# A change to a kernel

A Trainium2 kernel in Tile. Each change is traced through the code before it is run; then its result is given, and at the end why.

## The inputs

From the reference program:

~~~python
D_MODEL = 1024
BATCH = 1
SEQ = 256
DEPTH = 2
PL_DIM = 256
EPS = 1e-6
A_WIDTH = 512
A_GROUPS = 8
CONV_W = 3
SB_HEADS = 8
SB_HEAD_DIM = 64
SB_WIDTH = SB_HEADS * SB_HEAD_DIM
Q_BLOCK = 128
IN_EVEN = 3 * A_WIDTH + 3 * SB_WIDTH
MIX_EVEN = A_WIDTH + SB_WIDTH
C_WIDTH = 2048
C_GROUPS = 8
C_GROUP_DIM = C_WIDTH // C_GROUPS
CHUNK = 128
N_GROUPS = 4
EXP_PER_GROUP = 8
N_EXPERTS = N_GROUPS * EXP_PER_GROUP
TOP_K = 2
D_EXPERT = 256
N_EVEN = (DEPTH + 1) // 2
N_ODD = DEPTH // 2
kernel_name = "hybrid_conv_stickbreak_gmlp_hmoe"
_drawn_inputs = setup_inputs
def setup_inputs(seed: int = 0) -> dict:
    key = jax.random.key(seed)
    ks = jax.random.split(key, 24)
    D = D_MODEL
    return {
        "x": _nrm(ks[0], (BATCH, SEQ, D), 1.0),
        "p": _nrm(ks[1], (DEPTH, BATCH, SEQ, PL_DIM), 1.0),
        "norm_mix": _gain(ks[2], (DEPTH, D)),
        "norm_ffn": _gain(ks[3], (DEPTH, D)),
        "norm_pl": _gain(ks[4], (DEPTH, D)),
        "final_norm": _gain(ks[5], (D,)),
        "w_in_even": _nrm(ks[6], (N_EVEN, D, IN_EVEN), D ** -0.5),
        "conv_w_even": _nrm(ks[7], (N_EVEN, CONV_W, A_WIDTH), CONV_W ** -0.5),
        "w_out_even": _nrm(ks[8], (N_EVEN, MIX_EVEN, D), MIX_EVEN ** -0.5),
        "w_in_odd": _nrm(ks[9], (N_ODD, D, 2 * C_WIDTH), D ** -0.5),
        "g_v_odd": _gain(ks[10], (N_ODD, C_WIDTH)),
        "w_s_odd": _nrm(ks[11], (N_ODD, C_GROUPS, CHUNK, CHUNK), CHUNK ** -0.5),
        "b_s_odd": 1.0 + _nrm(ks[12], (N_ODD, C_GROUPS, CHUNK), 0.02),
        "w_out_odd": _nrm(ks[13], (N_ODD, C_WIDTH, D), C_WIDTH ** -0.5),
        "router_c": _nrm(ks[14], (DEPTH, D, N_GROUPS), D ** -0.5),
        "router_c_b": _nrm(ks[15], (DEPTH, N_GROUPS), 0.01),
        "router_f": _nrm(ks[16], (DEPTH, D, N_EXPERTS), D ** -0.5),
        "router_f_b": _nrm(ks[17], (DEPTH, N_EXPERTS), 0.01),
        "moe_w1": _nrm(ks[18], (DEPTH, N_EXPERTS, D, D_EXPERT), D ** -0.5),
        "moe_w3": _nrm(ks[19], (DEPTH, N_EXPERTS, D, D_EXPERT), D ** -0.5),
        "moe_w2": _nrm(ks[20], (DEPTH, N_EXPERTS, D_EXPERT, D), D_EXPERT ** -0.5),
        "w_pe": _nrm(ks[21], (DEPTH, PL_DIM, D), PL_DIM ** -0.5),
        "w_pg": _nrm(ks[22], (DEPTH, D, D), D ** -0.5),
    }
def setup_inputs(seed=0):
    import zlib
    import numpy as np
    out = dict(_drawn_inputs(seed))
    spreads = {}
    factors = {'norm_pl': 34.405,
     'final_norm': 7.271,
     'g_v_odd': 25.588,
     'b_s_odd': 17.959,
     'router_c_b': 24.66,
     'router_f_b': 3.669}
    for name, (base, spread) in spreads.items():
        noise = np.random.default_rng([zlib.crc32(name.encode()), seed]).standard_normal(out[name].shape)
        drawn = base * np.exp(spread * noise) if base else spread * noise
        out[name] = __import__('jax').numpy.asarray(drawn.astype(out[name].dtype))
    for name, factor in factors.items():
        out[name] = (out[name] * factor).astype(out[name].dtype)
    return out
~~~

## The kernel

This version passes the check below. Parts that the changes do not touch are left out, as marked.

~~~python
from contextlib import ExitStack
import concourse.bass as bass
import concourse.tile as tile
from concourse import mybir
from concourse.bass import ds
F32 = mybir.dt.float32
F32R = mybir.dt.float32r
BF16 = mybir.dt.bfloat16
I32 = mybir.dt.int32
AF = mybir.ActivationFunctionType
ALU = mybir.AluOpType
AX = mybir.AxisListType
P = 128
T = 256
D = 1024
KD = 8
EPS = 1e-6
NG = 4
EPG = 8
NE = 32
DE = 256
# ... lines 22 to 33 stand in the diff
         router_c, router_c_b, router_f, router_f_b,
# ... lines 35 to 40 stand in the diff
    bigp = ctx.enter_context(tc.tile_pool(name="bigp", bufs=BIG_BUFS))
    ap_ = ctx.enter_context(tc.tile_pool(name="actp", bufs=2))
    sp_ = ctx.enter_context(tc.tile_pool(name="smallp", bufs=2))
    pp = ctx.enter_context(tc.tile_pool(name="pp", bufs=2, space=bass.MemoryType.PSUM))
    def f(a):
        return a.bitcast(F32)
    def psum(name, tag="mm", dt=F32):
        n = 1024 if tag == "y" else 512
        return pp.tile([P, n], dt, name=name, tag=tag)
    def big(name, shape, dt=F32):
        return bigp.tile(shape, dt, name=name, tag="big")
# ... lines 52 to 55 left out
    def act(name, shape, dt=F32):
        return ap_.tile(shape, dt, name=name, tag=act_tag.get(name, name))
    def small(name, shape, dt=F32):
        return sp_.tile(shape, dt, name=name, tag=name)
    loads, units = [], []
    pos = {"load": 0, "split": 0, "take": 0}
    raws = {}
    def add_load(srcs, b):
        loads.append((srcs, b))
        return len(loads) - 1
    def add_chunk(src, b, eng="a", parts=1):
# ... lines 67 to 75 left out
    def emit_loads(upto):
        while pos["load"] < min(upto, len(loads)):
            i = pos["load"]
            srcs, b = loads[i]
            raw = rawp.tile([P, 2048], F32, name="raw", tag="raw")
            rv = raw.rearrange("p (a b) -> p a b", b=b)
            for src, o in srcs:
                nc.sync.dma_start(rv[:, o:o + src.shape[1], :], src)
            raws[i] = rv
            pos["load"] += 1
    done = {}
    def emit_split(i):
        b, pieces, eng = units[i]
        emit_loads(max(pc[0] for pc in pieces) + 1)
        wh = whp.tile([P, 2048], F32R, name="wh", tag="wh", bufs=WH_BUFS)
        wl = whp.tile([P, 2048], F32R, name="wl", tag="wl", bufs=WL_BUFS)
        wh = wh.rearrange("p (a b) -> p a b", b=b)
        wl = wl.rearrange("p (a b) -> p a b", b=b)
        for li, rs, ds_, cs in pieces:
            src = raws[li][:, rs, :]
# ... lines 96 to 100 left out
        done[i] = (wh, wl)
    def take():
        i = pos["take"]
        pos["take"] += 1
# ... lines 105 to 112 stand in the diff
    def row_chunks(w, c0, **kw):
        v = w[:, c0:c0 + 512].rearrange("(k p) n -> p k n", p=P)
        for k0 in (0, 4):
            add_chunk(v[:, k0:k0 + 4, :], 512, **kw)
    def out_chunk(w, kt, **kw):
        add_chunk(w.rearrange("(k p) n -> p k n", p=P)[:, kt:kt + 2, :], D, **kw)
    def moe_units(li):
        def w13(w, e):
            return add_load([(w[li, e].rearrange("(p k) n -> p k n", k=KD), 0)], DE)
        def half(l1, l3, k0):
            s = slice(k0, k0 + 4)
# ... lines 124 to 129 stand in the diff
                half(l1, l3, 0)
# ... lines 131 to 155 stand in the diff
    for b in range(4):
        row_chunks(w_in_odd[0], 2048 + 512 * b)
# ... lines 158 to 165 stand in the diff
        nc.tensor.matmul(ps, xl, wh, start=False, stop=False)
        nc.tensor.matmul(ps, xh, wl, start=False, stop=stop)
    h = cp.tile([P, 2, D], F32, name="h")
    def gain(row, eng=None):
        g = cp.tile([P, D], F32, name="grow", tag="grow", bufs=GROW_BUFS)
        (eng or nc.gpsimd).dma_start(g, row.to_broadcast([P, D]))
        return g
    nc.sync.dma_start(h[:, 0], x[0, 0:P, :])
    g_mix0 = gain(norm_mix[0:1, :], nc.sync)
# ... lines 175 to 182 left out
    ident = cp.tile([P, P], F32, name="ident")
    nc.vector.tensor_scalar(ident, jp, 0.0, None, op0=ALU.is_equal)
# ... lines 185 to 202 left out
    slots = cp.tile([P, NG, P], F32, name="slots")
    nc.gpsimd.iota(slots, pattern=[[256, NG], [1, P]], base=0, channel_multiplier=0,
                   allow_small_or_imprecise_dtypes=True)
# ... lines 206 to 214 left out
    gv_c = 12
    def make_cols():
        tpc = psum("tpc", "tp")
        nc.tensor.transpose(tpc[:, 0:28], rows, ident[0:28, 0:28])
# ... lines 219 to 226 stand in the diff
        return wr, br
    class Norm:
        def __init__(self, g):
            self.ss = small("ss", [P, 2, 2])
# ... lines 231 to 252 stand in the diff
            rb = act("rbc", [P, T])
            nc.vector.tensor_copy(rb, ps[:, 0:T])
            return rb
    def rstd_of(a, b):
# ... lines 257 to 261 left out
    def turn(norm, tt, n, hi, lo):
        tp = psum("tp", "tp")
        for j in range(4):
            k = 4 * n + j
            nc.tensor.transpose(tp[:, j * P:(j + 1) * P], norm.hg[:, tt, k * P:(k + 1) * P], ident)
        tv = tp.rearrange("p (k t) -> p k t", t=P)
        dh = hi[:, 4 * n:4 * n + 4, tt * P:(tt + 1) * P]
        nc.scalar.copy(dh, tv)
        nc.vector.tensor_tensor(lo[:, 4 * n:4 * n + 4, tt * P:(tt + 1) * P], tv, f(dh),
                                op=ALU.subtract)
    def proj_cols(xH, xL):
        wh, wl = take()
        ps = psum("pc")
        for c in range(2):
            o = ps[:, c * T:(c + 1) * T]
            s = slice(c * P, (c + 1) * P)
            for k in range(KD):
                nc.tensor.matmul(o, wh[:, k, s], xH[:, k, :], start=(k == 0), stop=False)
                nc.tensor.matmul(o, wh[:, k, s], xL[:, k, :], start=False, stop=False)
                nc.tensor.matmul(o, wl[:, k, s], xH[:, k, :], start=False, stop=(k == KD - 1))
        return ps.rearrange("p (c t) -> p c t", t=T)
    def proj_rows(xH, xL, tag="mm"):
        pss = [psum("pr", tag) for _ in range(2)]
        for i in range(2):
            wh, wl = take()
            for tt in range(2):
                s = slice(tt * P, (tt + 1) * P)
                for k in range(4):
                    kk = 4 * i + k
# ... lines 291 to 297 stand in the diff
            for n in range(2):
                c = slice(n * 512, (n + 1) * 512)
# ... lines 300 to 313 stand in the diff
        xH = big("xTH", [P, KD, T], F32R)
# ... lines 315 to 322 stand in the diff
        ps = proj_cols(xH, xL)
        rb = norm.rows()
        nc.vector.scalar_tensor_tensor(qk[:, 0, 0:2, :], ps, 0.125, bt(rb), op0=ALU.mult,
                                       op1=ALU.mult)
        ps = proj_cols(xH, xL)
        nc.vector.scalar_tensor_tensor(qk[:, 0, 2:4, :], ps, 0.125, bt(rb), op0=ALU.mult,
                                       op1=ALU.mult)
        rb2 = act("rbc", [P, T])
        nc.vector.tensor_tensor(rb2, rb, rb, op=ALU.mult)
        for i in range(2):
# ... lines 333 to 338 stand in the diff
        yH = big("yH", [P, 8, T], F32R)
        yL = big("yL", [P, 8, T], F32R)
        zs, sps, aTs = {}, {}, {}
        def att_z(hp):
# ... lines 343 to 362 left out
        def att_sum(hp):
            z, sp = zs[hp], sps[hp]
            for i in range(2):
                nc.tensor.matmul(z[:, i, 0:256], negtri, sp[:, i, 0:256], start=False, stop=True,
                                 skip_group_check=True)
                nc.tensor.matmul(z[:, i, 128:256], negones, sp[:, i, 256:384], start=False,
                                 stop=True, skip_group_check=True)
                nc.tensor.matmul(z[:, i, 256:384], negtri, sp[:, i, 256:384], start=False,
                                 stop=True, skip_group_check=True)
            nc.scalar.activation(sp, z[:, :, 0:384], AF.Exp)
            aTs[hp] = sp
        def att_av(hp):
            aT = aTs[hp]
            yb = psum("yb", "tp").rearrange("p (i t) -> p i t", t=T)
            for i in range(2):
                vs = slice(hp * P, (hp + 1) * P)
                nc.tensor.matmul(yb[:, i, :], v[:, 0, vs], aT[:, i, 0:256], start=True, stop=True)
                nc.tensor.matmul(yb[:, i, 128:256], v[:, 1, vs], aT[:, i, 256:384], start=False,
                                 stop=True, skip_group_check=True)
            for i in range(2):
                rr = slice(i * 64, (i + 1) * 64)
# ... lines 384 to 402 stand in the diff
            acc = act("hs", [P, 2, T])
            for c in range(2):
                j = 2 * i + c
                nc.vector.tensor_scalar(acc[:, c], zc[:, c, 0:T], cols[:, j:j + 1], None,
                                        op0=ALU.mult)
                for w in (1, 2):
                    nc.vector.scalar_tensor_tensor(acc[:, c], zc[:, c, w:T + w],
# ... lines 410 to 428 stand in the diff
        v = [big("v0", [P, 4, 512]), big("v1", [P, 4, 512])]
        ssp = small("ssp", [P, 2, 4])
        for b in range(4):
            pss = proj_rows(xH, xL)
            if b == 0:
# ... lines 434 to 439 stand in the diff
                sq = act("junk", [P, 512], BF16)
                nc.vector.scalar_tensor_tensor(sq, v[tt][:, b, :], 1.0 / 2048, v[tt][:, b, :],
                                               op0=ALU.mult, op1=ALU.mult,
                                               accum_out=ssp[:, tt, b:b + 1])
# ... lines 444 to 449 left out
        ss = small("ssv", [P, 2, 2])
        nc.vector.tensor_tensor(ss, ssp[:, :, 0:2], ssp[:, :, 2:4], op=ALU.add)
        rv = rstd_of(ss[:, :, 0], ss[:, :, 1])
        wms = big("wms", [P, 2, 8, P])
        for c in range(2):
# ... lines 455 to 460 stand in the diff
            for j in range(2):
                dt = 2 * i + j
                for c in range(2):
                    vs = slice((dt % 4) * P, (dt % 4) * P + P)
# ... lines 465 to 467 left out
            for j in range(2):
                dt = 2 * i + j
                bb = b_bc[:, i, :].unsqueeze(1).to_broadcast([P, 2, P])
                nc.vector.scalar_tensor_tensor(
                    gt[:, j, :].rearrange("p (c t) -> p c t", t=P),
                    gps[:, j, :].rearrange("p (c t) -> p c t", t=P),
                    cols[:, gv_c + dt:gv_c + 1 + dt], bb, op0=ALU.mult, op1=ALU.add)
            nc.vector.tensor_tensor(gt, gt, u, op=ALU.mult)
            yH = act("yH", [P, 2, T], F32R)
# ... lines 477 to 490 stand in the diff
        for tt in range(2):
            tp = psum("tp", "tp")
            for k in range(2):
                nc.tensor.transpose(tp[:, k * P:(k + 1) * P], ptok[:, tt, k::2], ident)
            tv = tp[:, 0:256].rearrange("p (k t) -> p k t", t=P)
            dh = pH[:, :, tt * P:(tt + 1) * P]
# ... lines 497 to 521 stand in the diff
        for tt in range(2):
            o = lps[:, tt * 64:tt * 64 + 36]
            for k in range(KD):
                nc.tensor.matmul(o, hT[:, k, tt * P:(tt + 1) * P], wr[:, k, :], start=(k == 0),
# ... lines 526 to 531 stand in the diff
            m = small(tagp + "m", [P, 2])
            nc.vector.tensor_reduce(m, vals, axis=AX.X, op=ALU.max)
            eq = small(tagp + "e", [P, 2, n])
            nc.vector.tensor_tensor(eq, vals, bc(m, n), op=ALU.is_equal)
# ... lines 536 to 546 left out
        rps = psum("rps", "mm")
# ... lines 548 to 553 left out
        nc.tensor.matmul(rps[:, 8:12], ones_b, Gb[:, 1, :], start=False, stop=True)
        rsel = small("rsel", [P, 2, NG])
        nc.vector.tensor_tensor(rsel, rps[:, 0:8].rearrange("p (a b) -> p a b", b=NG), G,
                                op=ALU.mult)
# ... lines 558 to 577 stand in the diff
            else:
                nc.scalar.copy(dh[:, k0:k0 + 4, :], pv)
# ... lines 580 to 591 stand in the diff
        zc = small("zcs", [P, 2])
        nc.vector.tensor_reduce(zc, ec, axis=AX.X, op=ALU.add)
        pr = small("pr", [P, 2, NG, EPG])
        nc.vector.tensor_tensor(pr, lg[:, :, NG:36].rearrange("p a (g e) -> p a g e", e=EPG),
# ... lines 596 to 598 left out
        m1, E1 = first_max(lsel, EPG, "f1")
# ... lines 600 to 603 left out
        nc.vector.tensor_tensor(lsel, lsel, bc(m1, EPG), op=ALU.subtract)
# ... lines 605 to 611 left out
        nc.vector.tensor_tensor(rz, rz, r, op=ALU.mult)
        nc.vector.tensor_tensor(lsel, lsel, bc(rz, EPG), op=ALU.mult)
        comb = cp.tile([P, 2, NG * EPG + 1], F32, name="comb", tag="comb")
        nc.vector.tensor_tensor(comb[:, :, 0:NE].rearrange("p a (g e) -> p a g e", e=EPG),
# ... lines 616 to 623 stand in the diff
        nc.vector.tensor_copy(cmi, cmax)
        nc.vector.tensor_tensor(rsel, gbase, G, op=ALU.mult)
        kov = small("kov", [P, 2])
        nc.vector.tensor_reduce(kov, rsel, axis=AX.X, op=ALU.add)
        nc.vector.scalar_tensor_tensor(kov, key, -128.0, kov, op0=ALU.add, op1=ALU.subtract)
        def slot_rows(S, gi, name):
            n = EPG if gi is not None else NE
            c0 = EPG * gi if gi is not None else 0
# ... lines 632 to 641 stand in the diff
            nc.scalar.copy(st, ps[:, 128:128 + T])
            return gt, st
        def scatter(st, oH, oL, tt, n):
            s = slice(tt * P, (tt + 1) * P)
            c = slice(n * 512, (n + 1) * 512)
            ps = psum("sc", "tp")
# ... lines 648 to 664 stand in the diff
            nc.scalar.activation(sl, hps[e][:, 0:DE], AF.Silu, scale=gts[:, EPG:EPG + 1])
            he = act("he", [P, DE])
            nc.vector.scalar_tensor_tensor(he, sl, gts[:, e % EPG:e % EPG + 1],
                                           hps[e][:, DE:2 * DE], op0=ALU.mult, op1=ALU.mult)
            return he
        def turn_hidden(he):
            tp = psum("htp", "tp")
            for j in range(2):
                nc.tensor.transpose(tp[:, j * P:(j + 1) * P], he[:, j::2], ident)
            gH = act("gH", [P, 2, P], F32R)
            gL = act("gL", [P, 2, P], F32R)
            tv = tp[:, 0:256].rearrange("p (j t) -> p j t", t=P)
# ... lines 677 to 683 stand in the diff
            wh, wl = take()
            for n in range(2):
                c = slice(n * 512, (n + 1) * 512)
# ... lines 687 to 710 stand in the diff
                for tt in range(2):
                    extra.append(lambda tt=tt, n=n: scatter(st, o[:, 0], o[:, 1], tt, n))
# ... lines 713 to 738 stand in the diff
                    nc.vector.scalar_tensor_tensor(he, sl, gts[:, ds(ei, 1)], hp[:, DE:2 * DE],
                                                   op0=ALU.mult, op1=ALU.mult)
                    tp = psum("htp", "tp")
                    for j in range(2):
# ... lines 743 to 797 stand in the diff
            for tt in range(2):
                gt = act("gt", [P, 512])
                nc.scalar.activation(gt, pss[tt], AF.Sigmoid, scale=r[:, tt:tt + 1])
# ... lines 801 to 807 stand in the diff
        t = act("ptok", [P, 2, 256])
        nc.gpsimd.dma_start(t, p[li, 0].rearrange("(a t) d -> t a d", t=P))
        return t
    def dump():
        for tt in range(2):
            nc.scalar.dma_start(out[0, tt * P:(tt + 1) * P, :], h[:, tt])
        ctx.close()
# ... lines 815 to 833 stand in the diff
    w_sT, b_bc = wsb[:, 0], wsb[:, 1]
    w_raw = big("w_raw", [P, 8, P])
    nc.gpsimd.dma_start(w_raw, w_s_odd[0].rearrange("g t s -> t g s"))
    nc.gpsimd.dma_start(b_bc.rearrange("p g t -> p (g t)"),
                        b_s_odd.rearrange("o g t -> o (g t)").to_broadcast([P, 1024]))
    r1 = router_operands(1)
    p1 = load_p(1)
    def make_w_sT():
        for g0 in (0, 4):
            tp = psum("wtp", "tp")
            for k in range(4):
# ... lines 845 to 858 stand in the diff
                                op0=ALU.mult)
        nc.sync.dma_start(out[0, tt * P:(tt + 1) * P, :], norm.hg[:, tt])
    ctx.close()
# ... lines 862 to 864 left out
def kernel(**inputs):
# ... lines 866 to 870 left out
    for name in _INS:
        a = np.ascontiguousarray(inputs[name])
        arrays[f"in_{name}_dram"] = a
        args.append(nc.dram_tensor(f"in_{name}_dram", a.shape, mybir.dt.from_np(a.dtype),
                                   kind="ExternalInput").ap())
    args.append(nc.dram_tensor("out_0_dram", (1, T, D), F32, kind="ExternalOutput").ap())
# ... lines 877 to 880 left out
~~~

## The check

Each version is built for the chip and then run in the instruction-level simulator with its race detector on. The run must end, and the outputs must be finite and agree with the reference within bounds. A version can fail by a data race, a semaphore race, a deadlock, NaN or inf, wrong values, a read of memory that it has not written, or a refusal by the build. The simulator fills memory that was never written with NaN and refuses most reads of bytes that still belong to an earlier tile. Tile gives a tile its slot at its first write; tiles of one tag take their slots in the order in which the code first writes them, while other ready work may be reordered; a deadlock over slots is found when the kernel is built.

## Change 1, to the kernel above

~~~diff
--- before.py
+++ after.py
@@ -22,12 +22,13 @@
 HEADS = 8
 NEG = -1.0e30
 RAW_BUFS = 6
-GROW_BUFS = 1
-WH_BUFS = 4
+WH_BUFS = 3
 WL_BUFS = 3
 AHEAD = 2
 BIG_BUFS = 6
+GROW_BUFS = 1
 OVER_AT = 20
+EVEN_ENG = "aadada"
 def body(tc, x, p, norm_mix, norm_ffn, norm_pl, final_norm,
          w_in_even, conv_w_even, w_out_even,
          w_in_odd, g_v_odd, w_s_odd, b_s_odd, w_out_odd,
@@ -35,6 +36,7 @@
          moe_w1, moe_w3, moe_w2, w_pe, w_pg, out, stop=None):
     nc = tc.nc
     ctx = ExitStack()
+    ctx.enter_context(tc.manual_schedule())
     cp = ctx.enter_context(tc.tile_pool(name="cp", bufs=1))
     rawp = ctx.enter_context(tc.tile_pool(name="rawp", bufs=RAW_BUFS))
     whp = ctx.enter_context(tc.tile_pool(name="whp", bufs=2))
@@ -105,8 +107,7 @@
         while pos["split"] < min(i + 1 + AHEAD, len(units)):
             emit_split(pos["split"])
             pos["split"] += 1
-        last = max(pc[0] for pc in units[i][1])
-        emit_loads(last + RAW_BUFS)
+        emit_loads(max(pc[0] for pc in units[pos["split"] - 1][1]) + 1 + RAW_BUFS - 2)
         return done.pop(i)
     def col_chunk(w, c0, **kw):
         add_chunk(w[:, c0:c0 + 256].rearrange("(k p) n -> p k n", p=P), 256, **kw)
@@ -124,6 +125,8 @@
             units.append((512, [(l1, s, slice(0, 4), slice(0, DE)),
                                 (l3, s, slice(0, 4), slice(DE, 2 * DE))], "a"))
         for e in range(NE + 1):
+            if e == NE - 1:
+                pe_chunk(li, 1)
             if e < NE:
                 l1 = w13(moe_w1, e)
                 l3 = w13(moe_w3, e)
@@ -131,25 +134,34 @@
                 half(l1, l3, 4)
             if e > 0:
                 add_chunk(moe_w2[li, e - 1].rearrange("(p j) n -> p j n", j=2), D)
+    pe_load = {}
+    def pe_chunk(li, n):
+        src = w_pe[li].rearrange("(p j) n -> p j n", j=2)[:, :, n * 512:(n + 1) * 512]
+        pe_load[li, n] = add_load([(src, 0)], 512)
+    def pe_split(li, n):
+        li_ = pe_load[li, n]
+        emit_loads(li_ + 1)
+        src = raws.pop(li_)[:, 0:2, :]
+        wh = cp.tile([P, 2, 512], F32R, name="wpeH", tag="wpeH")
+        wl = cp.tile([P, 2, 512], F32R, name="wpeL", tag="wpeL")
+        nc.scalar.copy(wh, src)
+        nc.vector.tensor_tensor(wl, src, f(wh), op=ALU.subtract)
+        return wh, wl
     wi, wo = w_in_even[0], w_out_even[0]
     col_chunk(wi, 1536, parts=2, eng="d")
     for c0 in (1792, 2048, 2304):
         col_chunk(wi, c0)
     row_chunks(wi, 2560)
     for i in range(2):
-        for c0 in (0, 1024, 512):
-            col_chunk(wi, c0 + 256 * i, eng="d")
+        for j, c0 in enumerate((0, 1024, 512)):
+            col_chunk(wi, c0 + 256 * i, eng=EVEN_ENG[3 * i + j])
     EVEN_ORDER = [4, 6, 0, 2]
-    for kt in EVEN_ORDER:
-        out_chunk(wo, kt, eng="d")
-    def pe_unit(li, n):
-        src = w_pe[li].rearrange("(p j) n -> p j n", j=2)[:, :, n * 512:(n + 1) * 512]
-        l = add_load([(src, 0)], 512)
-        units.append((512, [(l, slice(0, 2), slice(0, 2), slice(0, 512))], "a"))
+    for i, kt in enumerate(EVEN_ORDER):
+        if i == 3:
+            pe_chunk(0, 0)
+        out_chunk(wo, kt)
     def layer_units(li):
-        pe_unit(li, 0)
         moe_units(li)
-        pe_unit(li, 1)
         for c0 in (0, 512):
             row_chunks(w_pg[li], c0)
     layer_units(0)
@@ -158,8 +170,10 @@
     col_chunk(w_in_odd[0], 0)
     for i in range(8):
         if i < 7:
-            col_chunk(w_in_odd[0], 256 * (i + 1), eng="d")
-        out_chunk(w_out_odd[0], 2 * i, eng="d")
+            col_chunk(w_in_odd[0], 256 * (i + 1))
+        else:
+            pe_chunk(1, 0)
+        out_chunk(w_out_odd[0], 2 * i)
     layer_units(1)
     def mm3(ps, xh, xl, wh, wl, start, stop):
         nc.tensor.matmul(ps, xh, wh, start=start, stop=False)
@@ -219,8 +233,8 @@
         nc.vector.tensor_copy(cols, tpc[:, 0:28])
     def router_operands(li):
         wr = cp.tile([P, KD, 36], F32, name=f"wr{li}", tag="wr", bufs=2)
-        nc.gpsimd.dma_start(wr[:, :, 0:NG], router_c[li].rearrange("(p k) n -> p k n", k=KD))
-        nc.gpsimd.dma_start(wr[:, :, NG:36], router_f[li].rearrange("(p k) n -> p k n", k=KD))
+        nc.gpsimd.dma_start(wr[:, :, 0:NG], router_c[li].rearrange("(k p) n -> p k n", p=P))
+        nc.gpsimd.dma_start(wr[:, :, NG:36], router_f[li].rearrange("(k p) n -> p k n", p=P))
         br = cp.tile([P, 36], F32, name=f"br{li}", tag="br", bufs=2)
         nc.gpsimd.dma_start(br[:, 0:NG], router_c_b[li:li + 1, :].to_broadcast([P, NG]))
         nc.gpsimd.dma_start(br[:, NG:36], router_f_b[li:li + 1, :].to_broadcast([P, NE]))
@@ -231,22 +245,22 @@
             self.g = g
             self.hg = big("hg", [P, 2, D])
             self.r = None
-        def quarter(self, tt, n, eng="a"):
+        def gained(self, tt, n):
             c = slice(n * 512, (n + 1) * 512)
             nc.vector.tensor_tensor(self.hg[:, tt, c], h[:, tt, c], self.g[:, c], op=ALU.mult)
+        def square(self, tt, n):
+            c = slice(n * 512, (n + 1) * 512)
             junk = act("junk", [P, 512], BF16)
-            if eng == "a":
-                nc.scalar.activation(junk, h[:, tt, c], AF.Square, scale=1.0 / 32.0,
-                                     accum_out=self.ss[:, tt, n:n + 1])
-            else:
-                nc.vector.scalar_tensor_tensor(junk, h[:, tt, c], 1.0 / D, h[:, tt, c],
-                                               op0=ALU.mult, op1=ALU.mult,
-                                               accum_out=self.ss[:, tt, n:n + 1])
+            nc.scalar.activation(junk, h[:, tt, c], AF.Square, scale=1.0 / 32.0,
+                                 accum_out=self.ss[:, tt, n:n + 1])
+        def quarter(self, tt, n):
+            self.gained(tt, n)
+            self.square(tt, n)
         def rstd(self):
             self.r = rstd_of(self.ss[:, :, 0], self.ss[:, :, 1])
             return self.r
         def rows(self):
-            ps = psum("rb", "mm")
+            ps = psum("rb", "tp")
             for tt in range(2):
                 nc.tensor.transpose(ps[:, tt * P:(tt + 1) * P],
                                     self.r[:, tt:tt + 1].to_broadcast([P, P]), ident)
@@ -291,7 +305,7 @@
                     mm3(pss[tt], xH[:, kk, s], xL[:, kk, s], wh[:, k, :], wl[:, k, :],
                         kk == 0, kk == KD - 1)
         return pss
-    def out_acc(ps, ys, first, last):
+    def out_acc(ps, ys, first, last, after=None):
         wh, wl = take()
         for tt in range(2):
             s = slice(tt * P, (tt + 1) * P)
@@ -300,14 +314,28 @@
                 for j, (yH, yL) in enumerate(ys):
                     mm3(ps[tt][:, c], yH[:, s], yL[:, s], wh[:, j, c], wl[:, j, c],
                         first and j == 0, last and j == 1)
+                if after is not None:
+                    after(tt, n)
     def add_h(ps, tt, n):
         c = slice(n * 512, (n + 1) * 512)
         nc.vector.tensor_tensor(h[:, tt, c], h[:, tt, c], ps, op=ALU.add)
-    def finish_mixer(ops, norm):
-        for tt in range(2):
-            for n in range(2):
-                add_h(ops[tt][:, n * 512:(n + 1) * 512], tt, n)
-                norm.quarter(tt, n)
+    def turn_plain(norm, tt, n, hT):
+        tp = psum("tp", "tp")
+        for j in range(4):
+            k = 4 * n + j
+            nc.tensor.transpose(tp[:, j * P:(j + 1) * P], norm.hg[:, tt, k * P:(k + 1) * P], ident)
+        nc.scalar.copy(hT[:, 4 * n:4 * n + 4, tt * P:(tt + 1) * P],
+                       tp.rearrange("p (k t) -> p k t", t=P))
+    def finish_mixer(ops, ys, nxt):
+        hT = big("hT", [P, KD, T])
+        def after(tt, n):
+            add_h(ops[tt][:, n * 512:(n + 1) * 512], tt, n)
+            nxt.quarter(tt, n)
+            if tt == 1:
+                turn_plain(nxt, 0, n, hT)
+        out_acc(ops, ys, False, True, after)
+        turn_plain(nxt, 1, 0, hT)
+        return hT
     def bt(a):
         return a.unsqueeze(1).to_broadcast([P, 2, T])
     def even_mixer(norm, g_next, ptok):
@@ -315,8 +343,12 @@
         xL = big("xTL", [P, KD, T], F32R)
         for tt in range(2):
             for n in range(2):
-                norm.quarter(tt, n)
+                norm.gained(tt, n)
+            for n in range(2):
                 turn(norm, tt, n, xH, xL)
+        for tt in range(2):
+            for n in range(2):
+                norm.square(tt, n)
         r = norm.rstd()
         make_cols()
         qk = big("qk", [P, 2, 4, T])
@@ -333,6 +365,7 @@
             ps = proj_cols(xH, xL)
             nc.vector.tensor_tensor(qk[:, 1, 2 * i:2 * i + 2, :], ps, bt(rb), op=ALU.mult)
         vps = proj_rows(xH, xL)
+        pT = turn_p(ptok)
         v = big("v", [P, 2, 512])
         for tt in range(2):
             nc.scalar.activation(v[:, tt], vps[tt], AF.Copy, scale=r[:, tt:tt + 1])
@@ -384,19 +417,7 @@
                 nc.scalar.copy(yH[rr, 4 + hp, :], yb[rr, i, :])
                 nc.vector.tensor_tensor(yL[rr, 4 + hp, :], yb[rr, i, :], f(yH[rr, 4 + hp, :]),
                                         op=ALU.subtract)
-        steps = {0: [(att_z, 0), (att_z, 1)], 1: [(att_sum, 0), (att_sum, 1)],
-                 2: [(att_av, 0), (att_av, 1), (att_z, 2), (att_z, 3)],
-                 3: [(att_sum, 2), (att_sum, 3)], 4: [(att_av, 2), (att_av, 3)]}
-        for i in range(2):
-            def go(s):
-                for fn, hp in steps.get(3 * i + s, []):
-                    fn(hp)
-            go(0)
-            hps = proj_cols(xH, xL)
-            hs = act("hs", [P, 2, T])
-            nc.vector.tensor_tensor(hs, hps, bt(rb2), op=ALU.mult)
-            go(1)
-            gps = proj_cols(xH, xL)
+        def conv(gps, hs, i):
             zc = act("zc", [P, 2, T + 2])
             nc.vector.memset(zc[:, :, 0:2], 0.0)
             nc.vector.tensor_tensor(zc[:, :, 2:T + 2], gps, hs, op=ALU.mult)
@@ -410,19 +431,43 @@
                                                    cols[:, 4 * w + j:4 * w + j + 1], acc[:, c],
                                                    op0=ALU.mult, op1=ALU.add)
             nc.vector.tensor_tensor(acc, acc, bt(rb), op=ALU.mult)
-            go(2)
-            bps = proj_cols(xH, xL)
+            return acc
+        def conv_out(bps, acc, i):
             nc.vector.tensor_tensor(acc, bps, acc, op=ALU.mult)
             nc.scalar.copy(yH[:, 2 * i:2 * i + 2, :], acc)
             nc.vector.tensor_tensor(yL[:, 2 * i:2 * i + 2, :], acc, f(yH[:, 2 * i:2 * i + 2, :]),
                                     op=ALU.subtract)
-        pT = turn_p(ptok)
+        att_z(0)
+        att_z(1)
+        for i in range(2):
+            hps = proj_cols(xH, xL)
+            hs = act("hs", [P, 2, T])
+            nc.vector.tensor_tensor(hs, hps, bt(rb2), op=ALU.mult)
+            att_sum(2 * i) if i == 0 else att_av(2)
+            att_sum(1) if i == 0 else att_av(3)
+            gps = proj_cols(xH, xL)
+            acc = conv(gps, hs, i)
+            if i == 0:
+                att_av(0)
+                att_av(1)
+                att_z(2)
+                att_z(3)
+            bps = proj_cols(xH, xL)
+            conv_out(bps, acc, i)
+            if i == 0:
+                att_sum(2)
+                att_sum(3)
         ops = [psum("ops", "y") for _ in range(2)]
+        nxt = Norm(g_next)
         for i, kt in enumerate(EVEN_ORDER):
-            out_acc(ops, [(yH[:, kt + j, :], yL[:, kt + j, :]) for j in range(2)], i == 0, i == 3)
-        nxt = Norm(g_next)
-        finish_mixer(ops, nxt)
-        return nxt, pT
+            ys = [(yH[:, kt + j, :], yL[:, kt + j, :]) for j in range(2)]
+            if i < 3:
+                out_acc(ops, ys, i == 0, False)
+            if i == 2:
+                pT = pT + pe_split(0, 0)
+            if i == 3:
+                hT = finish_mixer(ops, ys, nxt)
+        return nxt, hT, pT
     def odd_mixer(norm, xH, xL, w_sT, b_bc, make_w_sT, g_next, ptok):
         r = norm.rstd()
         rb = None
@@ -434,6 +479,7 @@
                 rb = norm.rows()
             if b == 2:
                 make_w_sT()
+                pT = turn_p(ptok)
             for tt in range(2):
                 nc.scalar.activation(v[tt][:, b, :], pss[tt], AF.Gelu_apprx_tanh,
                                      scale=r[:, tt:tt + 1])
@@ -455,6 +501,7 @@
             nc.vector.tensor_scalar(wms[:, c], w_sT, rv[:, c:c + 1], None, op0=ALU.mult)
         u_next = proj_u()
         ops = [psum("ops", "y") for _ in range(2)]
+        nxt = Norm(g_next)
         for i in range(8):
             u = u_next
             gps = psum("gps", "tp").rearrange("p (j t) -> p j t", t=T)
@@ -477,14 +524,15 @@
             yL = act("yL", [P, 2, T], F32R)
             nc.scalar.copy(yH, gt)
             nc.vector.tensor_tensor(yL, gt, f(yH), op=ALU.subtract)
+            ys = [(yH[:, j, :], yL[:, j, :]) for j in range(2)]
             if i < 7:
                 u_next = proj_u()
+                out_acc(ops, ys, i == 0, False)
+                if i == 6:
+                    pT = pT + pe_split(1, 0)
             else:
-                pT = turn_p(ptok)
-            out_acc(ops, [(yH[:, j, :], yL[:, j, :]) for j in range(2)], i == 0, i == 7)
-        nxt = Norm(g_next)
-        finish_mixer(ops, nxt)
-        return nxt, pT
+                hT = finish_mixer(ops, ys, nxt)
+        return nxt, hT, pT
     def turn_p(ptok):
         pH = cp.tile([P, 2, T], F32R, name="pH", tag="pH")
         pL = cp.tile([P, 2, T], F32R, name="pL", tag="pL")
@@ -497,25 +545,19 @@
             nc.scalar.copy(dh, tv)
             nc.vector.tensor_tensor(pL[:, :, tt * P:(tt + 1) * P], tv, f(dh), op=ALU.subtract)
         return pH, pL
-    def embed(pT, pe, n):
-        pH, pL = pT
-        wh, wl = take()
-        for tt in range(2):
+    def embed(pT, pe, n, tts=(0, 1)):
+        pH, pL, wh, wl = pT
+        for tt in tts:
             s = slice(tt * P, (tt + 1) * P)
-            ps = psum("peps", "mm")
+            ps = psum("peps", "y")[:, 0:512]
             for j in range(2):
                 mm3(ps, pH[:, j, s], pL[:, j, s], wh[:, j, :], wl[:, j, :], j == 0, j == 1)
             nc.scalar.copy(pe[:, tt, n * 512:(n + 1) * 512], ps)
-    def moe(li, norm, wr, br, pT, g_next):
+    def moe(li, norm, hT, wr, br, pT, g_next):
         hg = norm.hg
-        hT = big("hT", [P, KD, T])
-        for tt in range(2):
-            for k0 in (0, 4):
-                tp = psum("tp", "tp")
-                for k in range(4):
-                    nc.tensor.transpose(tp[:, k * P:(k + 1) * P], hg[:, tt, k0 + k::KD], ident)
-                nc.scalar.copy(hT[:, k0:k0 + 4, tt * P:(tt + 1) * P],
-                               tp.rearrange("p (k t) -> p k t", t=P))
+        pe = big("pe", [P, 2, D])
+        embed(pT, pe, 0, (0,))
+        turn_plain(norm, 1, 1, hT)
         r = norm.rstd()
         lps = psum("lps", "mm")
         lg = small("lg", [P, 2, 36])
@@ -526,6 +568,7 @@
                                  stop=(k == KD - 1))
             nc.vector.scalar_tensor_tensor(lg[:, tt], o, r[:, tt:tt + 1], br, op0=ALU.mult,
                                            op1=ALU.add)
+        embed(pT, pe, 0, (1,))
         def bc(a, n):
             return a.unsqueeze(2).to_broadcast([P, 2, n])
         def first_max(vals, n, tagp, extra=None):
@@ -558,20 +601,34 @@
         key = small("key", [P, 2])
         nc.vector.tensor_reduce(key, rsel, axis=AX.X, op=ALU.add)
         Ss, state = {}, {}
+        hps, ys = {}, {}
+        def up(e, half):
+            gi = e // EPG
+            if half == 0:
+                hps[e] = psum("hps", "mm")
+            wh, wl = take()
+            for k in range(4):
+                kk = 4 * half + k
+                mm3(hps[e], xgH[:, gi % 2, kk, :], xgL[:, gi % 2, kk, :], wh[:, k, :], wl[:, k, :],
+                    kk == 0, kk == KD - 1)
         xgH = big("xgH", [P, 2, KD, P], F32R)
         xgL = big("xgL", [P, 2, KD, P], F32R)
         def select(gi):
-            S = act("S", [P, 2, P])
+            S = act("S", [P, 2, P], F32R)
             for tt in range(2):
                 nc.vector.tensor_scalar(S[:, tt], slots[:, gi, :], key[:, tt:tt + 1], None,
                                         op0=ALU.is_equal)
             Ss[gi] = S
-        def gather(S, k0, dh, dl, dfull=None):
+        def gather(S, k0, dh, dl, dfull=None, exact=None):
             ps = psum("gat", "tp")
+            srcs = [(hgH, S), (hgL, S)] if exact is None else [(hg, f(S))]
             for k in range(4):
+                i = 0
                 for tt in range(2):
-                    nc.tensor.matmul(ps[:, k * P:(k + 1) * P], hg[:, tt, k0 + k::KD], S[:, tt],
-                                     start=(tt == 0), stop=(tt == 1))
+                    for src, sel in srcs:
+                        nc.tensor.matmul(ps[:, k * P:(k + 1) * P], src[:, tt, k0 + k::KD],
+                                         sel[:, tt], start=(i == 0), stop=(i == 2 * len(srcs) - 1))
+                        i += 1
             pv = ps.rearrange("p (k t) -> p k t", t=P)
             if dfull is not None:
                 nc.scalar.copy(dfull[:, k0:k0 + 4, :], pv)
@@ -580,12 +637,18 @@
                 nc.vector.tensor_tensor(dl[:, k0:k0 + 4, :], pv, f(dh[:, k0:k0 + 4, :]),
                                         op=ALU.subtract)
         def gather_group(gi, k0):
-            gather(Ss[gi], k0, xgH[:, gi % 2], xgL[:, gi % 2])
+            gather(Ss[gi], k0, xgH[:, gi % 2], xgL[:, gi % 2], exact=True if gi == 0 else None)
         select(0)
         gather_group(0, 0)
         gather_group(0, 4)
-        pe = big("pe", [P, 2, D])
-        embed(pT, pe, 0)
+        hgH = big("hgH", [P, 2, D], F32R)
+        hgL = big("hgL", [P, 2, D], F32R)
+        def split_h(tt):
+            nc.scalar.copy(hgH[:, tt], hg[:, tt])
+            nc.vector.tensor_tensor(hgL[:, tt], hg[:, tt], f(hgH[:, tt]), op=ALU.subtract)
+        rk = small("rk", [P, NG])
+        nc.vector.tensor_copy(rk, rps[:, 8:12])
+        up(0, 0)
         ec = small("ec", [P, 2, NG])
         nc.vector.tensor_tensor(ec, lc, bc(mc, NG), op=ALU.subtract)
         nc.scalar.activation(ec, ec, AF.Exp)
@@ -616,8 +679,6 @@
                                 lsel.unsqueeze(2).to_broadcast([P, 2, NG, EPG]),
                                 G.unsqueeze(3).to_broadcast([P, 2, NG, EPG]), op=ALU.mult)
         nc.vector.tensor_copy(comb[:, :, NE:NE + 1], r.unsqueeze(2))
-        rk = small("rk", [P, NG])
-        nc.vector.tensor_copy(rk, rps[:, 8:12])
         cmax = small("cmax", [P, 1])
         nc.vector.tensor_reduce(cmax, rk, axis=AX.X, op=ALU.max)
         cmi = small("cmi", [P, 1], I32)
@@ -632,10 +693,10 @@
             ps = psum("sl", "tp")
             for o, c, m in ((0, c0, n), (n, NE, 1)):
                 for tt in range(2):
-                    nc.tensor.matmul(ps[:, o:o + m], S[:, tt], comb[:, tt, c:c + m],
+                    nc.tensor.matmul(ps[:, o:o + m], f(S)[:, tt], comb[:, tt, c:c + m],
                                      start=(tt == 0), stop=(tt == 1))
             for tt in range(2):
-                nc.tensor.transpose(ps[:, 128 + tt * P:128 + (tt + 1) * P], S[:, tt], ident)
+                nc.tensor.transpose(ps[:, 128 + tt * P:128 + (tt + 1) * P], f(S)[:, tt], ident)
             gt = small(name, [P, n + 1])
             nc.vector.tensor_copy(gt, ps[:, 0:n + 1])
             st = act("ST", [P, T], F32R)
@@ -648,17 +709,6 @@
             nc.tensor.matmul(ps, st[:, s], oH[:, c], start=True, stop=False)
             nc.tensor.matmul(ps, st[:, s], oL[:, c], start=False, stop=True)
             add_h(ps, tt, n)
-        state[0] = slot_rows(Ss[0], 0, "gts")
-        hps, ys = {}, {}
-        def up(e, half):
-            gi = e // EPG
-            if half == 0:
-                hps[e] = psum("hps", "mm")
-            wh, wl = take()
-            for k in range(4):
-                kk = 4 * half + k
-                mm3(hps[e], xgH[:, gi % 2, kk, :], xgL[:, gi % 2, kk, :], wh[:, k, :], wl[:, k, :],
-                    kk == 0, kk == KD - 1)
         def hidden(e):
             gts = state[e // EPG][0]
             sl = act("sl", [P, DE])
@@ -677,7 +727,7 @@
             nc.scalar.copy(gH, tv)
             nc.vector.tensor_tensor(gL, tv, f(gH), op=ALU.subtract)
             return gH, gL
-        def down(e, gH, gL):
+        def down(e, gH, gL, after=None):
             gi = e // EPG
             if e % EPG == 0:
                 ys[gi] = psum("yps", "y")
@@ -687,24 +737,21 @@
                 for j in range(2):
                     mm3(ys[gi][:, c], gH[:, j, :], gL[:, j, :], wh[:, j, c], wl[:, j, c],
                         e % EPG == 0 and j == 0, e % EPG == EPG - 1 and j == 1)
-        def group_out(gi):
-            o = big("o", [P, 2, D], F32R)
-            for n in range(2):
-                c = slice(n * 512, (n + 1) * 512)
-                nc.scalar.copy(o[:, 0, c], ys[gi][:, c])
-                nc.vector.tensor_tensor(o[:, 1, c], ys[gi][:, c], f(o[:, 0, c]), op=ALU.subtract)
-            return o
+                if after is not None:
+                    after(n)
+        def group_out(gi, n, o):
+            c = slice(n * 512, (n + 1) * 512)
+            nc.scalar.copy(o[:, 0, c], ys[gi][:, c])
+            nc.vector.tensor_tensor(o[:, 1, c], ys[gi][:, c], f(o[:, 0, c]), op=ALU.subtract)
         extra = []
         def pop():
             if extra:
                 extra.pop(0)()
         def queue_in(gi):
-            def a():
-                select(gi)
-                gather_group(gi, 0)
             def c():
                 state[gi] = slot_rows(Ss[gi], gi, "gts")
-            extra.extend([a, lambda: gather_group(gi, 4), c])
+            extra.extend([lambda: select(gi), lambda: gather_group(gi, 0),
+                          lambda: gather_group(gi, 4), c])
         def queue_out(gi, o):
             st = state[gi][1]
             for n in range(2):
@@ -713,26 +760,29 @@
         def overflow():
             cnt = nc.values_load(cmi[0:1, 0:1], min_val=0, max_val=T)
             with tc.If(cnt > P):
-                S = act("Sov", [P, 2, P])
+                S = act("Sov", [P, 2, P], F32R)
                 for tt in range(2):
                     nc.vector.tensor_scalar(S[:, tt], slots[:, 0, :], kov[:, tt:tt + 1], None,
                                             op0=ALU.is_equal)
-                xg = big("xgo", [P, KD, P])
+                ovf = big("ovf", [P, 2, D])
+                xg = ovf[:, 0].rearrange("p (k t) -> p k t", t=P)
                 gather(S, 0, None, None, xg)
                 gather(S, 4, None, None, xg)
                 gts, st = slot_rows(S, None, "gtso")
                 with tc.For_i(0, NE, 1) as ei:
-                    wt = {}
-                    for nm, w, k in (("w1", moe_w1, KD), ("w3", moe_w3, KD), ("w2", moe_w2, 2)):
-                        t = rawp.tile([P, 2048], F32, name=nm + "o", tag="raw")
-                        wt[nm] = t.rearrange("p (a b) -> p a b", a=k)
-                        nc.sync.dma_start(wt[nm], w[li, ds(ei, 1)].rearrange(
+                    def whole(w, k):
+                        t = rawp.tile([P, 2048], F32, name="wo", tag="raw")
+                        t = t.rearrange("p (a b) -> p a b", a=k)
+                        nc.sync.dma_start(t, w[li, ds(ei, 1)].rearrange(
                             "o (p k) n -> p (o k) n", k=k))
+                        return t
                     hp = psum("hps", "mm")
-                    for i, nm in enumerate(("w1", "w3")):
+                    for i, w in enumerate((moe_w1, moe_w3)):
+                        wt = whole(w, KD)
                         for k in range(KD):
                             nc.tensor.matmul(hp[:, i * DE:(i + 1) * DE], xg[:, k, :],
-                                             wt[nm][:, k, :], start=(k == 0), stop=(k == KD - 1))
+                                             wt[:, k, :], start=(k == 0), stop=(k == KD - 1))
+                    w2 = whole(moe_w2, 2)
                     sl = act("sl", [P, DE])
                     nc.scalar.activation(sl, hp[:, 0:DE], AF.Silu, scale=gts[:, NE:NE + 1])
                     he = act("he", [P, DE])
@@ -743,55 +793,69 @@
                         nc.tensor.transpose(tp[:, j * P:(j + 1) * P], he[:, j::2], ident)
                     gT = act("gTo", [P, 2, P])
                     nc.vector.tensor_copy(gT, tp[:, 0:256].rearrange("p (j t) -> p j t", t=P))
-                    o = big("oo", [P, 2, D], F32R)
                     for n in range(2):
                         c = slice(n * 512, (n + 1) * 512)
                         yp = psum("yop", "tp")
                         for j in range(2):
-                            nc.tensor.matmul(yp, gT[:, j, :], wt["w2"][:, j, c], start=(j == 0),
+                            nc.tensor.matmul(yp, gT[:, j, :], w2[:, j, c], start=(j == 0),
                                              stop=(j == 1))
-                        nc.scalar.copy(o[:, 0, c], yp)
-                        nc.vector.tensor_tensor(o[:, 1, c], yp, f(o[:, 0, c]), op=ALU.subtract)
+                        nc.scalar.copy(ovf[:, 1, c], yp)
                     for tt in range(2):
                         for n in range(2):
-                            scatter(st, o[:, 0], o[:, 1], tt, n)
-        prev = None
-        for e in range(NE + 1):
+                            c = slice(n * 512, (n + 1) * 512)
+                            ps = psum("sc", "tp")
+                            nc.tensor.matmul(ps, f(st)[:, tt * P:(tt + 1) * P], ovf[:, 1, c],
+                                             start=True, stop=True)
+                            add_h(ps, tt, n)
+        up(0, 1)
+        state[0] = slot_rows(Ss[0], 0, "gts")
+        he = {0: hidden(0)}
+        extra.extend([lambda: split_h(0), lambda: split_h(1)])
+        for e in range(1, NE + 1):
             if e < NE:
-                if e % EPG == EPG - 3 and e // EPG < NG - 1:
+                if e % EPG == EPG - 4 and e // EPG < NG - 1:
                     queue_in(e // EPG + 1)
                 if e == OVER_AT:
                     overflow()
                 up(e, 0)
-                if prev is not None:
-                    gHL = turn_hidden(prev[1])
+                gHL = turn_hidden(he.pop(e - 1))
                 pop()
                 up(e, 1)
-                he = hidden(e)
+                if e == NE - 1:
+                    wpe1 = pe_split(li, 1)
+                he[e] = hidden(e)
                 pop()
             else:
-                gHL = turn_hidden(prev[1])
-            if prev is not None:
-                down(prev[0], *gHL)
-                if prev[0] % EPG == EPG - 1:
-                    queue_out(prev[0] // EPG, group_out(prev[0] // EPG))
-            pop()
-            prev = (e, he) if e < NE else None
+                gHL = turn_hidden(he.pop(e - 1))
+            if e == NE:
+                break
+            down(e - 1, *gHL)
+            if e % EPG == 0:
+                o = big("o", [P, 2, D], F32R)
+                for n in range(2):
+                    group_out(e // EPG - 1, n, o)
+                queue_out(e // EPG - 1, o)
+            else:
+                pop()
+        assert not extra
+        o = big("o", [P, 2, D], F32R)
+        down(NE - 1, *gHL, after=lambda n: group_out(NG - 1, n, o))
         nxt = Norm(g_next())
-        for n in range(2):
-            for tt in range(2):
-                pop()
-                nxt.quarter(tt, n)
-        return pe, nxt
-    def per_layer(norm, pT, pe, g_next, after=None):
+        queue_out(NG - 1, o)
+        return pe, nxt, pT[0:2] + wpe1, [lambda: pop() for _ in range(4)]
+    def per_layer(norm, pT, pe, arrive, g_next, after=None):
         xH = big("xTH", [P, KD, T], F32R)
         xL = big("xTL", [P, KD, T], F32R)
-        for n in range(2):
-            for tt in range(2):
-                turn(norm, tt, n, xH, xL)
+        quarters = [(0, 0), (1, 0), (0, 1), (1, 1)]
+        for i, (tt, n) in enumerate(quarters):
+            arrive[i]()
+            norm.quarter(tt, n)
+            if i == 1:
+                embed(pT, pe, 1, (0,))
+            turn(norm, tt, n, xH, xL)
+        embed(pT, pe, 1, (1,))
         r = norm.rstd()
-        embed(pT, pe, 1)
-        nxt = Norm(g_next)
+        nxt = Norm(g_next())
         for n in range(2):
             c = slice(n * 512, (n + 1) * 512)
             pss = proj_rows(xH, xL)
@@ -801,7 +865,8 @@
                 nc.vector.tensor_tensor(gt, gt, pe[:, tt, c], op=ALU.mult)
                 nc.vector.tensor_tensor(h[:, tt, c], h[:, tt, c], gt, op=ALU.add)
                 nxt.quarter(tt, n)
-                if after is not None:
+            if after is not None:
+                for tt in range(2):
                     after(nxt, tt, n)
         return nxt
     def load_p(li):
@@ -815,19 +880,15 @@
     r0 = router_operands(0)
     p0 = load_p(0)
     g_ffn0 = gain(norm_ffn[0:1, :])
-    norm, pT = even_mixer(Norm(g_mix0), g_ffn0, p0)
-    if stop == "m0":
-        return dump()
-    pe, norm = moe(0, norm, *r0, pT, lambda: gain(norm_pl[0:1, :]))
-    if stop == "moe0":
-        return dump()
+    norm, hT, pT = even_mixer(Norm(g_mix0), g_ffn0, p0)
+    pe, norm, pT, arrive = moe(0, norm, hT, *r0, pT, lambda: gain(norm_pl[0:1, :]))
     xT = {}
     def turn_next(nxt, tt, n):
         if not xT:
             xT["h"] = big("xTH1", [P, KD, T], F32R)
             xT["l"] = big("xTL1", [P, KD, T], F32R)
         turn(nxt, tt, n, xT["h"], xT["l"])
-    norm = per_layer(norm, pT, pe, gain(norm_mix[1:2, :]), turn_next)
+    norm = per_layer(norm, pT, pe, arrive, lambda: gain(norm_mix[1:2, :]), turn_next)
     if stop == "pl0":
         return dump()
     wsb = big("wsb", [P, 2, 8, P])
@@ -845,14 +906,10 @@
                 nc.tensor.transpose(tp[:, k * P:(k + 1) * P], w_raw[:, g0 + k, :], ident)
             nc.vector.tensor_tensor(w_sT[:, g0:g0 + 4, :], tp.rearrange("p (k t) -> p k t", t=P),
                                     causal.unsqueeze(1).to_broadcast([P, 4, P]), op=ALU.mult)
-    norm, pT = odd_mixer(norm, xT["h"], xT["l"], w_sT, b_bc, make_w_sT,
-                         gain(norm_ffn[1:2, :]), p1)
-    if stop == "m1":
-        return dump()
-    pe, norm = moe(1, norm, *r1, pT, lambda: gain(norm_pl[1:2, :]))
-    if stop == "moe1":
-        return dump()
-    norm = per_layer(norm, pT, pe, gain(final_norm.unsqueeze(0)))
+    norm, hT, pT = odd_mixer(norm, xT["h"], xT["l"], w_sT, b_bc, make_w_sT,
+                             gain(norm_ffn[1:2, :]), p1)
+    pe, norm, pT, arrive = moe(1, norm, hT, *r1, pT, lambda: gain(norm_pl[1:2, :]))
+    norm = per_layer(norm, pT, pe, arrive, lambda: gain(final_norm.unsqueeze(0)))
     r = norm.rstd()
     for tt in range(2):
         nc.vector.tensor_scalar(norm.hg[:, tt], norm.hg[:, tt], r[:, tt:tt + 1], None,
~~~

### Trace

1. The hunks, in order.
- Constants: `WH_BUFS` 4 to 3; `EVEN_ENG` new.
- `tc.manual_schedule()` entered around the whole body.
- `take()`: new load lookahead on tag "raw" (6 slots).
- `pe_chunk`/`pe_split`: `w_pe` leaves the unit list; new cp tags "wpeH", "wpeL" (1 slot each).
- Router weights load as `(k p)`; `hT` is built by `turn_plain` from contiguous column blocks.
- `Norm.quarter` split into `gained` and `square`; `rows` moves to PSUM tag "tp".
- `finish_mixer` runs inside the last `out_acc` and makes `hT` ("big").
- Even mixer reordered; `turn_p` earlier; `Norm(g_next)` earlier.
- `embed` moves to PSUM tag "y".
- `moe`: `pe` first, `S` becomes F32R, new "big" tiles `hgH`, `hgL`; `rk` copied earlier; loop starts at e=1.
- Overflow: one tile `ovf` replaces `xgo` and `oo`.
- `per_layer` pops the last four scatters through `arrive`.

2. Unit order against `take()`. The pe units and the `take()` in `embed` are both gone. MoE list: up(0) twice; for e=1..31 two halves then `w2[e-1]`; then `w2[31]`. The code takes `up(0,0)`, `up(0,1)`, then `up(e,0)`, `up(e,1)`, `down(e-1)`, and `down(NE-1)` last. The sequences agree. The even conv order stays hs, gps, bps against columns 0, 1024, 512.

3. "wh" with 3 slots. `take(i)` splits up to unit i+2, so i, i+1, i+2 are live. The readers of unit i-1 are written before `take(i)`, since every caller issues its matmuls right after its take. Three slots hold it, as `WL_BUFS = 3` counts the same way.

4. "raw" with 6 slots. With m the last load of the newest split unit, loads go to index m+4. The unit `half(l1, l3, 0)` has m = l3 while l1 and l3 are both still needed by the second half: l1, l3 and four more make 6. While the loads are released in order, load j reuses the slot of j-6. At m = l3(31), load m+4 is the sixth after m-2, the pe(li,1) load, which was added before l1(31). That split happens in `take` of `down(29)` (unit i+2 for order down(29), up(31,0) is i+1; so the split of up(31,0) comes at `take` of `up(30,1)`). `pe_split(li, 1)` is written only after `up(31, 1)`.

5. Does that close a cycle? Call the pe load q; l1(31)=q+1, l3(31)=q+2, w2[30]=q+3, w2[31]=q+4, w_pg loads q+5 onward. At `up(30,1)` loads go to q+6, the seventh load counted from q, which needs a freed slot. Live raws: q, q+1, q+2 (until the half-4 split), q+3, q+4, q+5. The next take, `down(29)`, splits up(31,1), which frees q+1 and q+2 with no dependence on q+6. Slots come from a free pool, so q+6 can take q+1's slot. At `up(31,0)` w2[30] is split, loads reach q+7 (slot of q+2); at `up(31,1)` w2[31] is split, loads reach q+8 (slot of q+3). No cycle if the pool hands out any free slot; with strict rotation q+6 waits for `pe_split`, whose inputs are only q, and the splits before it need only q+1..q+4, issued earlier on the sync queue. Either way it resolves.

6. Overflow at e=20 needs "raw" slots inside `tc.If`. The block is scheduled as one unit. Before it, the last take is `down(18)`; the units after are up(20,0), up(20,1), so both halves are split, m = l3(20), and loads m+1..m+4 are held, their splits written after the block. Two slots are free. In the loop w1 and w3 take them, their matmuls release them, `w2` follows. Two suffice.

7. "big" with 6 slots, layer 0 mixer: hg, xH, xL, qk, v, yH, yL. The first hg is released after the four `turn` calls, now before qk. The next `hg` is first written in `finish_mixer`, when xH, xL, qk, v are done; yH, yL, hg, hT make 4.

8. "big" in `moe`. Written in order: hg, hT, `pe`, xgH, xgL, hgH, hgL. hT is last read by the router matmuls, so before hgH: hg, pe, xgH, xgL. `split_h(0)` at e=1 writes hgH and hgL: 6 live. `split_h(1)` reads hg last among printed lines; `gather` reads `hg` only with `exact`, for gi=0. So 5 live: pe, xgH, xgL, hgH, hgL. `o` at e=8 makes 6; its scatters pop at e=9 (three) and e=10, then it frees. `o` of e=16 frees at e=18. `ovf` at e=20 makes 6. `o` at e=24 frees by e=26. hgH and hgL end at the group-3 gathers (e=20, 21), so the last `o` and `nxt.hg` fit. In `per_layer`: pe, o, hg, xH, xL; then next hg, xTH1, xTL1 after o and the old hg end: pe, xH, xL, hg, xTH1, xTL1 = 6.

9. Odd mixer: hg is released after `turn_next`; xTH1, xTL1, wsb, w_raw, v0, v1 = 6; w_raw ends in `make_w_sT`, `wms` takes its slot. At i=7 `finish_mixer` writes hg and hT; the last `proj_u` was at i=6 and v0, v1, wms, wsb end before `out_acc`. Room exists.

10. The `extra` queue. e=1: three pops, two entries. e=4: `queue_in(1)` adds four: select, gather 0, gather 4 at e=4, `slot_rows` at e=5; slot gi%2=1 is unused by group 0. e=12 writes slot 0 after `up(7,1)`. e=8: four scatters, gone by e=10. After e=26 the queue is empty, so `assert not extra` holds. "ST": state[1] at e=5 while state[0] lives to e=10; state[2] at e=13. Two slots do it. At overflow, state[1]'s st ended at e=18, state[2]'s lives, the overflow st takes the second; state[3] comes at e=21.

11. PSUM "y", 2 slots. `embed(pT, pe, 0, (0,))` follows the last `add_h` of `ops[0]`; it gets that slot. In `per_layer`, ys[3] was read out by `group_out`. "mm": lps, rps, then `hps[0]` in `up(0,0)` needs lps freed (read by lg) and `hps[1]` needs rps, whose last reader `rk` now comes earlier. In the overflow block `hp` finds hps[19] already read by `hidden(19)`.

12. Single-slot tags. `wpeH` second write at e=31 follows both n=0 embeds; layer 1's follows `per_layer`. "grow": `gain(norm_pl)` follows ffn quarters; `g_next()` in `per_layer` now follows `norm.quarter`. `pH` for layer 1 at b==2 follows layer-0 embeds.

13. Values. `hT[:, k]` holds features kP+p and `wr` row (k p) matches. Gather keeps `k0 + k::KD` against `(p k)` weights. `hT[:, 4:8]` for tt=1 is written by `turn_plain(norm, 1, 1, hT)` before the router. The hi/lo gather with a one-hot F32R `S` sums hgH+hgL; stop at i=3. `arrive` pops n-major, tt-minor, equal to `quarters`. `after(n)` in `down` reads columns of bank n once its group stops.

14. Weighing. No printed line gives a certain fault. The tightest places are the "big" count of 6 at e=8 and at `ovf`, closed by `split_h(1)` ending hg, and the "raw" count in the If. Open: what `tc.manual_schedule()` changes; under strict order a slot wait at an engine queue head could deadlock. New space is 8 KiB of wpe against 8 KiB less wh. The forecast is a pass, with deadlock the next likeliest.

Verdict before the run: it passes the check (chance of passing: 60 in 100).

### Result

The version deadlocked.

~~~text
DeadlockException: Deadlock detected!
Tile wo_2933 (needed by I-2868, BassTileConditionalBlock from kernel.py::762) is waiting for a slot of tag 'raw' of pool 'rawp' (bufs=6); only 4 of that tag's slots are held (by raw_2748, raw_2789, raw_2816, raw_2818), but this control-flow block can't start until as many are free as its body uses.
If the tiles on a line above must be live at the same time, raise bufs= for their tag or give some of them another tag.
  line 934, in kernel: with tile.TileContext(nc) as tc:
~~~

## Trying a fix

The message says that the conditional block of `overflow` waits for "raw" slots while 4 of 6 are held. The last `take` before it is that of `down(18)`; it splits both halves of `up(20)`, so m is the load of `moe_w3` for expert 20. The changed `emit_loads(... + 1 + RAW_BUFS - 2)` then runs to m+4: w2[19], w1[21], w3[21], w2[20]. These 4 are split only after the block. Two slots remain, but the body calls `whole` three times, and the block must find its slots free before it starts, so step 6's reuse inside it does not count. The old line stopped at w3[21], holding 3. A repair that keeps the body's three "raw" tiles must leave three slots free. The lookahead line does this for both layers and keeps the body's loads.

~~~diff
--- before.py
+++ after.py
@@ -108,5 +108,5 @@
             emit_split(pos["split"])
             pos["split"] += 1
-        emit_loads(max(pc[0] for pc in units[pos["split"] - 1][1]) + 1 + RAW_BUFS - 2)
+        emit_loads(max(pc[0] for pc in units[pos["split"] - 1][1]) + 1 + RAW_BUFS - 3)
         return done.pop(i)
     def col_chunk(w, c0, **kw):
~~~

Loads now reach m+3, so w2[19], w1[21] and w3[21] are held at the block and 3 of 6 slots are free for its three `wo` tiles. `emit_split` still issues any load that it needs, and no space is added. Near the end of the experts, q to q+5 make exactly 6. The remaining risk is a second fault behind this one: another tag's count at the block, slot order under `tc.manual_schedule()`, or a wrong value. Chance of passing: 72 in 100.

The patched version passed the check.

The run confirms that three free "raw" slots admit the block in both layers and that nothing hidden behind it fails the check; it was not run on a chip. The patch cures the fault for the check and gives up one load of lookahead at every `take`. In the cause, "it splits both halves" is wrong: the take of `up(19,1)` had already split the first half of expert 20, and that of `down(18)` splits the second.

## Why change 1 failed

The message gives the rule that decides the case: a control-flow block cannot start until as many slots of a tag are free as its body uses. The runs bear out three for "raw": with two free the build deadlocks, with three it passes. Before the change, `emit_loads(last + RAW_BUFS)` counted from the unit being taken and not from the newest one split, and this left three free for a body that also had three "raw" tiles.

On a chip. The build stops while the instructions are being ordered, so no program exists and nothing reaches a chip.

The trace in hindsight. Step 6 reached the place and counted correctly: four loads held, two slots free. It then closed with "In the loop w1 and w3 take them, their matmuls release them, `w2` follows. Two suffice." That let a slot released inside the block serve a later tile of the same block, which was not checked. The same count on the kernel before the change gives three free, so the change spent a margin that step 6 never compared. Step 14 said "No printed line gives a certain fault", which is false for the new `emit_loads` line in `take()`; it listed the count as tight but attached the deadlock risk to `tc.manual_schedule()`, which the patched version keeps. Step 4 first placed the split of up(31,0) at `down(29)`, then corrected it to `up(30,1)`, which is right. Step 8 dated the group-3 gathers to e=20 and e=21; both pop at e=20 and only `slot_rows` is left for e=21, which changes no count. Steps 4 and 5 count from the lookahead line that the patch changes, so their load indices are one lower in the patched version.

To carry over. When a change deepens a prefetch on a tag that a `tc.If` body also allocates from, and the body uses no more tiles of that tag than its `bufs`, count the slots held at the block's entry by tiles whose readers come after it, and compare the free slots with what the body uses of that tag (here three tiles), without counting on reuse inside the block. The same count on the old code shows the margin being spent.
